# A change to a kernel

A Trainium2 kernel in raw Bass. Each change is traced through the code before it is run; then its result is given, and at the end why.

## The inputs

From the reference program:

~~~python
D_MODEL = 1024
BATCH = 1
SEQ = 512
DEPTH = 2
N_A_LAYERS = DEPTH // 2
N_B_LAYERS = DEPTH - N_A_LAYERS
SSM_EXPAND = 2
D_INNER = SSM_EXPAND * D_MODEL
SSM_HEAD_DIM = 64
SSM_HEADS = D_INNER // SSM_HEAD_DIM
SSM_GROUPS = 4
SSM_STATE = 128
CONV_WIDTH = 4
CHUNK = 256
CONV_DIM = D_INNER + 2 * SSM_GROUPS * SSM_STATE
SSM_IN_DIM = D_INNER + CONV_DIM + SSM_HEADS
MLA_HEADS = 16
QK_NOPE = 64
QK_ROPE = 32
V_HEAD = 64
Q_LORA = 384
KV_LORA = 256
ROPE_BASE = 10000.0
Q_BLOCK = 128
MLA_IN_DIM = Q_LORA + MLA_HEADS * V_HEAD
EPS = 1e-6
DEPTH_2 = 1
CHUNK_2 = 128
A_WIDTH = D_MODEL
A_HEADS = 8
A_HEAD_DIM = A_WIDTH // A_HEADS
B_WIDTH = D_MODEL
B_GROUPS = 16
B_GROUP_DIM = B_WIDTH // B_GROUPS
CONV_WIDTH_2 = 3
D_FF = ((8 * D_MODEL // 3 + 127) // 128) * 128
N_IN = 2 * A_WIDTH + 3 * B_WIDTH + 2 * D_MODEL
_drawn_inputs = setup_inputs
def setup_inputs(seed=0):
    out = dict(first_inputs(seed))
    for name, value in second_inputs(seed + 1).items():
        if name != "x":
            out[name + "_2"] = value
    return out
def setup_inputs(seed=0):
    import zlib
    import numpy as np
    out = dict(_drawn_inputs(seed))
    spreads = {}
    factors = {'g_pre': 3.906,
     'ssm_conv_b': 4.161,
     'ssm_g_out': 6.064,
     'kv_g_in': 8.0,
     'kv_g_latent': 8.0,
     'mla_g_q': 8.0,
     'g_final': 82.313,
     'sgu_norm_2': 100.375,
     'sgu_b_2': 92.041,
     'ffn2_norm_2': 20.116,
     'ssm_D': 2.926,
     'ffn1_norm_2': 8.0,
     'mix_norm_2': 3.879,
     'conv_w_2': 3.138,
     'w_proj_b_2': 3.172}
    for name, (base, spread) in spreads.items():
        noise = np.random.default_rng([zlib.crc32(name.encode()), seed]).standard_normal(out[name].shape)
        drawn = base * np.exp(spread * noise) if base else spread * noise
        out[name] = __import__('jax').numpy.asarray(drawn.astype(out[name].dtype))
    for name, factor in factors.items():
        out[name] = (out[name] * factor).astype(out[name].dtype)
    return out
~~~

## The kernel

This version passes the check below. Parts that the changes do not touch are left out, as marked.

~~~python
from collections import defaultdict
from contextlib import ExitStack
import numpy as np
import concourse.bass as bass
from concourse import mybir
F32 = mybir.dt.float32
F32R = mybir.dt.float32r
BF16 = mybir.dt.bfloat16
I32 = mybir.dt.int32
ACT = mybir.ActivationFunctionType
ALU = mybir.AluOpType
AX = mybir.AxisListType
D = 1024
S = 512
KT = D // 128
EPS = 1e-6
FT = 22
NR = 4
NS = 3
AHEAD = NS - 1
N_CONST = 16
BIG = -3.0e38
SCALE = 96 ** -0.5
MAGIC = 12582912.0
PI = float(np.float32(np.pi)) - 2e-7
OFF = [0, 512, 896, 1152]
POFF = [0, 128, 384, 768]
TOFF = [0, 512, 1024, 896]
READY = [3, 1]
MLA_ORDER = [3, 4, 5, 6, 0, 1, 2, 7, 8, 9, 10]
VECS = [("g_pre0", 8), ("g_pre1", 8), ("conv_w", 96), ("conv_b", 24), ("ssm_D", 16), ("g_out", 16),
        ("kv_g_in", 8), ("kv_g_latent", 2), ("g_q", 3), ("g_final", 8), ("ffn1_norm", 8), ("mix_norm", 8),
        ("sgu_norm", 8), ("conv_w2", 24), ("ffn2_norm", 8), ("final_norm", 8), ("dt_bias", 1), ("A_log", 1),
        ("inv", 1), ("sign", 1)]
def vec_columns():
    at, out = 0, {}
    for name, n in VECS:
        out[name] = (at, n)
        at += n
    return out, at
def conv_units(g):
    return [32 + g, 36 + g] + [16 + 4 * g + j for j in range(4)]
def pair_units():
    z, out = 0, []
    for g in range(4):
        rest = conv_units(g + 1) if g < 3 else []
        for j in range(4):
            mine = []
            for i in range(2):
                if rest and not (i == 1 and j % 2 == 1):
                    mine.append(rest.pop(0))
                else:
                    mine.append(z)
                    z += 1
            out.append(mine)
    return out
def unit_order():
    seq = [("ssm_in", 40)]
    seq += [("ssm_in", n) for n in conv_units(0)]
    for units in pair_units():
        seq += [("ssm_in", n) for n in units]
    seq += [("ssm_in", 14), ("ssm_in", 15)]
    seq += [("ssm_out_a", k) for k in range(8)]
    seq += [("ssm_out_b", n) for n in range(8)]
    seq += [("kv_down", k) for k in range(4)]
    seq += [("mla_in", n) for n in MLA_ORDER]
    seq += [("ukv_v", n) for n in range(2)]
    for g in range(4):
        seq += [("qa", g), ("qb", g)]
    seq += [("mla_out", n) for n in range(8)]
    for f in ("ffn1", "ffn2"):
        for j in range(FT):
            seq += [(f + "_in", j), (f + "_in", FT + j)]
        seq += [(f + "_out", 3 * c + n) for c in range(8) for n in range(3)]
        if f == "ffn1":
            seq += [("mix_v", n) for n in range(8)]
            seq += [("mix_in", n) for n in range(8)]
            for j in range(8):
                seq += [("mix_in", 16 + j), ("mix_in", 24 + j), ("mix_in", 8 + j)]
            for j in range(8):
                seq += [("mix_in", 32 + j), ("proj_a", j), ("mix_in", 40 + j), ("proj_b", j)]
            seq += [("mix_out", n) for n in range(8)]
    return seq
def head_steps():
    out = [[("q", 0, 0), ("k", 0, 0), ("q", 0, 1)], [("q", 0, 2), ("k", 0, 1)]]
    for g in (1, 2, 3):
        out += [[("q", g, 0), ("k", g, 0)], [("q", g, 1)], [("q", g, 2)], [("k", g, 1)]]
    return out + [[], [], []]
def ssm_steps():
    steps, due, gates, no = [], [], [], 0
    def tile(n):
        nonlocal no
        no += 1
        now = [x for x in due if x[0] <= no]
        side = []
        for x in now:
            due.remove(x)
            side.append(x[1])
            if x[1][0] == "gsum":
                due.append((no + 3, ("gscale", x[1][1])))
        mine = gates[:]
        del gates[:]
        steps.append(("tile", n, mine, side))
        for what, m in mine:
            if what == "zgate" and m % 4 == 3:
                due.append((no + 1, ("gfold", m // 4)))
# ... lines 107 to 120 left out
    def unit(n):
        tile(n)
        if n < 16:
            steps.append(("zed", n))
            gates.append(("zgate", n))
        else:
            conv(n)
# ... lines 128 to 142 left out
    for q, (one, two) in enumerate(pair_units()):
# ... lines 144 to 158 left out
def turn_pieces():
    rest, out = 2 * np.pi, []
    for _ in range(4):
        e = np.floor(np.log2(rest))
        c = np.floor(rest / 2.0 ** (e - 7)) * 2.0 ** (e - 7)
        out.append(float(c))
        rest -= c
    return out + [float(np.float32(rest))]
class Sem:
    def __init__(self, handle):
        self.h = handle
        self.n = 0
    def next(self):
        self.n += 1
        return self.h, self.n
class Chain:
    def __init__(self, handle):
        self.h = handle
        self.n = 0
    def up(self):
        self.n += 1
        return self.h
class Waits:
    def __init__(self, engine):
        self.engine = engine
        self.met = {}
    def wait_ge(self, sem, value):
        if self.met.get(sem.name, 0) < value:
            self.met[sem.name] = value
            self.engine.wait_ge(sem, value)
class Banks:
    def __init__(self):
        self.bank, self.full, self.empty, self.before, self.top = {}, {}, {}, {}, {}
    def place(self, key, bank, full, empty):
        self.bank[key], self.full[key], self.empty[key] = bank, full, empty
        self.before[key] = self.top.get(bank)
        self.top[bank] = key
class Ring:
    def __init__(self, ids):
        self.ids, self.at = ids, 0
    def next(self):
        b = self.ids[self.at % len(self.ids)]
        self.at += 1
        return b
class Squares:
    def __init__(self):
        self.slot, self.square, self.folded, self.gone = {}, {}, {}, {}
        self.n, self.turn, self.last = 0, 0, [None, None]
    def add(self, key):
        self.n += 1
        self.square[key] = self.n
        if key[1]:
            i = self.turn % 2
            self.turn += 1
            self.slot[key] = i
            self.gone[key] = self.last[i]
            self.last[i] = key
    def fold(self, key):
        self.folded[key] = len(self.folded) + 1
def build(nc, dr, out):
    with ExitStack() as top:
        build_in(nc, dr, out, top)
def build_in(nc, dr, out, top):
    def sem(name):
        return top.enter_context(nc.semaphore(name))
    def sb(name, shape, dt=F32, stack=top):
        return stack.enter_context(nc.sbuf_tensor(name, shape, dt))
    raw = [sb(f"raw{i}", [128, 1024]) for i in range(NR)]
    wr = [sb(f"wr{i}", [128, 1024], F32R) for i in range(NS)]
    wl = [sb(f"wl{i}", [128, 1024], F32R) for i in range(NS)]
    XR = sb("XR", [128, KT, S], F32R)
    XL = sb("XL", [128, KT, S], F32R)
    H = sb("H", [128, KT, S])
    SQ = [sb(f"SQ{i}", [128, S]) for i in range(2)]
    ACC = sb("ACC", [128, S])
    TB = sb("TB", [128, S])
    RS = sb("RS", [128, S])
    cols, nv = vec_columns()
    vec = sb("vec", [128, nv])
    ident = sb("ident", [128, 128])
    ones = sb("ones", [128, 128])
    identb = sb("identb", [128, 128], BF16)
    mneg = sb("mneg", [128, 128], BF16)
    SV, SS, RN, RQ, RT, RP, GV, GW, GN = [sb(n, [128, 4]) for n in ("SV", "SS", "RN", "RQ", "RT", "RP", "GV", "GW",
                                                                     "GN")]
    gain2 = sb("gain2", [128, KT])
    PB = [top.enter_context(nc.psum_tensor(f"pb{i}", [128, S], F32)) for i in range(8)]
    ph = ExitStack()
    YN = sb("YN", [128, 16, S], F32, ph)
    SZ = [sb(f"SZ{i}", [128, S], F32, ph) for i in range(2)]
    ph2 = ExitStack()
    tri = sb("tri", [128, S], F32, ph2)
    pick = sb("pick", [64, 32], F32R, ph2)
    before = sb("before", [128, 128], F32, ph2)
    U = [sb(f"U{i}", [128, S + 3], F32, ph2) for i in range(2)]
    CV = [sb(f"CV{i}", [128, S], F32, ph2) for i in range(2)]
    XD = sb("XD", [128, 4, 4, 128], F32, ph2)
    BC = sb("BC", [128, 2, S], F32, ph2)
    CB = [sb(f"CB{i}", [128, 1280], F32, ph2) for i in range(2)]
    LL = [sb(f"LL{i}", [128, 2, 1664], F32, ph2) for i in range(2)]
    CH = sb("CH", [64, S], F32R, ph2)
    HQ = sb("HQ", [128, 128], F32R, ph2)
    DT, T1, T2, T3, CM = [sb(n, [128, 128], F32, ph2) for n in ("DT", "T1", "T2", "T3", "CM")]
    DTT = sb("DTT", [128, 4, 32], F32, ph2)
    NCT = sb("NCT", [128, 4, 32], F32, ph2)
    CMT = sb("CMT", [128, 4, 32], F32, ph2)
    negA = sb("negA", [128, 1], F32, ph2)
    prior = sb("prior", [128, 1], F32, ph2)
    ph2.close()
    YR = sb("YR", [128, 16, S], F32R, ph2)
    YL = sb("YL", [128, 16, S], F32R, ph2)
    ph2.close()
    ph.close()
    CQ = sb("CQ", [128, 2, 3, S], F32R, ph)
    CK = sb("CK", [128, 2, 2, S], F32R, ph)
    SG = sb("SG", [128, 8, S], F32, ph)
    VT = sb("VT", [128, 4, 1024], F32, ph)
    QT = [sb(f"QT{i}", [128, S], F32, ph) for i in range(5)]
    KH = [sb(f"KH{i}", [128, S], F32, ph) for i in range(4)]
    PP = [sb(f"PP{i}", [128, 1280], F32, ph) for i in range(3)]
    PT = [sb(f"PT{i}", [128, 1280], F32, ph) for i in range(2)]
    TQ = sb("TQ", [128, S], F32, ph)
    RK = sb("RK", [128, S], F32, ph)
    TA = sb("TA", [128, S], F32, ph)
    TS = sb("TS", [128, S], F32, ph)
    OT = sb("OT", [128, S], F32, ph)
    st4 = [sb(f"st4{i}", [128, 4, 4], F32, ph) for i in range(3)]
    craw = [PP[0][:, 0:512], PP[0][:, 512:1024], PP[1][:, 0:512], PP[1][:, 512:1024], PP[2][:, 0:512]]
    ph.close()
    HRS, HLS, GAS, UPS = [], [], [], []
    ph = ExitStack()
    HRS.append(sb("ffn1HR", [128, FT, S], F32R, ph))
    HLS.append(sb("ffn1HL", [128, FT, S], F32R, ph))
    GAS.append([sb(f"ffn1GA{i}", [128, S], F32, ph) for i in range(2)])
    UPS.append([sb(f"ffn1UP{i}", [128, S], F32, ph) for i in range(2)])
    ph.close()
    YA = sb("YA", [128, 2, 8, S], F32R, ph)
    VG = sb("VG", [128, 4, 1024], F32, ph2)
    UG = sb("UG", [128, 8, S], F32, ph2)
    BB = sb("BB", [128, 1024], F32, ph2)
    WS = sb("WS", [128, 8, 128], F32, ph2)
    G1 = [sb(f"G1{i}", [128, S], F32, ph2) for i in range(3)]
    vs = sb("vs", [128, 4, 2], F32, ph2)
    vr = sb("vr", [128, 4], F32, ph2)
    ph2.close()
    YB = sb("YB", [128, 2, 8, S], F32R, ph)
    MG = sb("MG", [128, 2, 8, S], F32R, ph)
    C1 = TB
    TP = [sb(f"TP{i}", [128, S + 2], F32, ph) for i in range(2)]
    CW = [sb("CW", [128, S], F32, ph), ACC]
    ph.close()
    HRS.append(sb("ffn2HR", [128, FT, S], F32R, ph))
    HLS.append(sb("ffn2HL", [128, FT, S], F32R, ph))
    GAS.append([sb(f"ffn2GA{i}", [128, S], F32, ph) for i in range(2)])
    UPS.append([sb(f"ffn2UP{i}", [128, S], F32, ph) for i in range(2)])
    ph.close()
    X, Kk, C = [SZ[1][:, 128 * i:128 * i + 128] for i in range(3)]
    def col(name, i=0):
        at = cols[name][0] + i
        return vec[:, at:at + 1]
    s_raw = [sem(f"s_raw{i}") for i in range(NR)]
    s_x = [sem(f"s_x{i}") for i in range(KT)]
    s_vec, s_pos, s_bias, s_ws, s_out = sem("s_vec"), sem("s_pos"), sem("s_bias"), sem("s_ws"), sem("s_out")
    s_hi, s_lo, s_unit = sem("s_hi"), sem("s_lo"), sem("s_unit")
    s_xhi, s_xlo = sem("s_xhi"), sem("s_xlo")
    s_res = sem("s_res")
    s_sq, s_fold, s_sums, s_sv = sem("s_sq"), sem("s_fold"), sem("s_sums"), sem("s_sv")
    s_groot, s_root, s_spread, s_rs, s_vroot = [sem("s_" + n) for n in ("groot", "root", "spread", "rs", "vroot")]
    s_const, s_warm = sem("s_const"), sem("s_warm")
    a_step, v_step, g_step = Chain(sem("s_act_step")), Chain(sem("s_dve_step")), Chain(sem("s_pool_step"))
    s_dtev, s_dtabs, s_dtexp, s_dtrec, s_dtrelu, s_dt = [sem("s_dt" + n) for n in ("ev", "abs", "exp", "rec", "relu", "")]
    s_nega, s_cum, s_prior, s_pv = sem("s_nega"), sem("s_cum"), sem("s_prior"), sem("s_pv")
    s_cm, s_hq, s_chh, s_chl = sem("s_cm"), sem("s_hq"), sem("s_chh"), sem("s_chl")
    s_flip, s_nct = sem("s_flip"), sem("s_nct")
    s_u, s_conv, s_silu = sem("s_u"), sem("s_conv"), sem("s_silu")
    s_mix, s_cb, s_tok, s_xd = sem("s_mix"), sem("s_cb"), sem("s_tok"), sem("s_xd")
    s_dec, s_ll, s_mul, s_y, s_yn = sem("s_dec"), sem("s_ll"), sem("s_mul"), sem("s_y"), sem("s_yn")
    s_zed, s_zsilu, s_zg, s_ynorm = sem("s_zed"), sem("s_zsilu"), sem("s_zg"), sem("s_ynorm")
    s_yhi, s_ylo = sem("s_yhi"), sem("s_ylo")
    s_rotarg, s_sin, s_rot = sem("s_rotarg"), sem("s_sin"), sem("s_rot")
    s_craw, s_kr, s_krope, s_ckhi, s_cklo = [sem("s_" + n) for n in ("craw", "kr", "krope", "ckhi", "cklo")]
    s_cqhi, s_cqlo = sem("s_cqhi"), sem("s_cqlo")
    s_rk, s_tq, s_sg, s_sgs, s_v, s_vt = sem("s_rk"), sem("s_tq"), sem("s_sg"), sem("s_sgs"), sem("s_v"), sem("s_vt")
    s_qp, s_qe, s_qt, s_kh = sem("s_qp"), sem("s_qe"), sem("s_qt"), sem("s_kh")
    s_sc, s_low, s_exp, s_tot = sem("s_sc"), sem("s_low"), sem("s_exp"), sem("s_tot")
    s_pwd, s_pwa, s_turn, s_pt = sem("s_pwd"), sem("s_pwa"), sem("s_turn"), sem("s_pt")
# ... lines 345 to 365 left out
    def whole(name, n):
        return s_unit, unit[name, n] + 1
    def tile_x(stage, t):
        return 8 * stage + t + 1
# ... lines 370 to 380 left out
    def sq_gone(key):
        return s_fold, sq.folded[key]
# ... lines 383 to 447 left out
    def place_project(h):
        for kind, g, i in pieces[h + 1]:
            if kind == "q":
                bk.place(("q", g, i), ring.next(), (s_qp, 3 * g + i + 1), (s_qe, 2 * g + i + 1) if i < 2 else
                         (s_qt, 4 * g + 4))
            else:
                bk.place(("k", g, i), ring.next(), whole(("qa", "qb")[i], g), (s_kh, 4 * g + 2 * i + 2))
# ... lines 455 to 519 left out
    def ffn_turn(f, j):
        return () if j < READY[f] else range(j + 1) if j == READY[f] else (j,)
    def queries(h):
        return QT[h % 4 if h % 4 < 3 else 3 + h // 4 % 2]
    def width(j):
        return dr[seq[j][0]][seq[j][1]].shape[1]
# ... lines 526 to 545 left out
            e.dma_start(out[n], H[:, n, :]).then_inc(s_out, 16)
        w.wait_ge(s_out, 16 * KT)
    @block.tensor
    def _(e):
        w = Waits(e)
        n_unit = [0]
        def take(name, n):
            j = unit[name, n]
            assert j == n_unit[0]
            n_unit[0] += 1
            w.wait_ge(s_lo, j + 1)
            return wr[j % NS], wl[j % NS]
        def opened(key):
            old = bk.before[key]
            if old is not None:
                w.wait_ge(*bk.empty[old])
            return PB[bk.bank[key]]
        def three(o, r, l, xr, xl, first, last):
            e.matmul(o, r, xr, start=first, stop=False)
            e.matmul(o, r, xl, start=False, stop=False)
            return e.matmul(o, l, xr, start=False, stop=last)
        def sums(key, at=0, bank=None):
            b = "sum " + (key if bank is None else bank)
            o = opened(b) if at == 0 else PB[bk.bank[b]]
            w.wait_ge(s_fold, sq.folded[key, sizes[key] - 1])
            for i in range(4):
                m = e.matmul(o[:, at + i:at + i + 1], accs[key][:, 128 * i:128 * i + 128], ones[:, 0:1], start=True,
                             stop=True)
            m.then_inc(s_sums, 1)
        def spread(key):
            o = opened("spread " + key)
            w.wait_ge(*rooted[key])
            r4 = root_of.get(key, RN)
            for i in range(4):
                m = e.transpose(o[:, 128 * i:128 * i + 128], r4[:, i:i + 1].to_broadcast([128, 128]), ident[:, :])
            m.then_inc(s_spread, 1)
        def tile_of(key, name, n, xr, xl, k=KT, ready=None, side=None):
            o = opened(key)
            r, l = take(name, n)
            for t in range(k):
                if t == k - 1 and side is not None:
                    side()
                if ready is not None:
                    w.wait_ge(ready[0], ready[1] + t + 1)
                c = slice(128 * t, 128 * t + 128)
                m = three(o[:, :], r[:, c], l[:, c], xr[:, t, :], xl[:, t, :], t == 0, t == k - 1)
            m.then_inc(s_unit, 1)
        def ssm_side(what, *m):
            if what == "xsum":
                sums("x")
            elif what == "xscale":
                spread("x")
            elif what == "prior":
                o = opened("prior")
                w.wait_ge(s_cum, 1)
                e.matmul(o[:, 0:1], before[:, :], CM[:, 127:128], start=True, stop=True).then_inc(s_prior, 1)
            elif what == "flip":
                o = opened("flip")
                w.wait_ge(s_dt, 1)
                w.wait_ge(s_cm, 1)
                e.transpose(o[:, 0:128], DT[:, :], ident[:, :])
                e.transpose(o[:, 128:256], CM[:, :], ident[:, :]).then_inc(s_flip, 1)
            elif what == "mix":
                g, k = m
                n = S - 128 * k
                o = opened(("mix", g, k))
                w.wait_ge(s_silu, max(conv_no[32 + g], conv_no[36 + g]) + 1)
                e.matmul(o[:, 0:n], BC[:, 0, 128 * k:128 * k + 128], BC[:, 1, 128 * k:S], start=True,
                         stop=True).then_inc(s_mix, 1)
            elif what == "tok":
                t = m[0]
                o = opened(("tok", t))
                w.wait_ge(s_silu, conv_no[16 + t] + 1)
                for i in range(4):
                    f = e.transpose(o[:, 128 * i:128 * i + 128], YN[:, t, 128 * i:128 * i + 128], ident[:, :])
                f.then_inc(s_tok, 1)
            elif what == "gsum":
                sums(f"g{m[0]}")
            elif what == "gscale":
                spread(f"g{m[0]}")
        def decays(q):
            w.wait_ge(s_chh, 1)
            w.wait_ge(s_chl, 1)
            for h in (2 * q, 2 * q + 1):
                o = opened(("decay", h))
                e.matmul(o[:, :], pick[:, h:h + 1].to_broadcast([64, 128]), CH[:, :], start=True,
                         stop=True).then_inc(s_dec, 1)
        def heads(q):
            j = q % 4
            y = opened(("y", q))
            w.wait_ge(s_mul, q + 1)
            w.wait_ge(s_xd, q + 1)
            for k in range(4):
                for p in range(2):
                    m = e.matmul(y[64 * p:64 * p + 64, 128 * k:S], XD[:, k, j, 64 * p:64 * p + 64],
                                 LL[q % 2][:, p, 512 * k:512 * k + S - 128 * k], start=k == 0, stop=k == 3)
            m.then_inc(s_y, 1)
        def first_mixer():
            for what, n, *more in steps:
                if what == "tile":
                    tile_of(("p", n), "ssm_in", n, XR, XL, ready=(s_xlo, 0) if n == 40 else None,
                            side=lambda: [ssm_side(*x) for x in more[1]])
                elif what == "decay":
                    decays(n)
                elif what == "y":
                    heads(n)
            for k in range(8):
                r, l = take("ssm_out_a", k)
                for t in (2 * k, 2 * k + 1):
                    w.wait_ge(s_ylo, t + 1)
                    for n in range(4):
                        o = opened(("oa", n)) if t == 0 else PB[4 + n]
                        c = slice(512 * (t % 2) + 128 * n, 512 * (t % 2) + 128 * n + 128)
                        m = three(o[:, :], r[:, c], l[:, c], YR[:, t, :], YL[:, t, :], t == 0, t == 15)
                    if t % 2 == 1:
                        m.then_inc(s_unit, 1)
                    for x in tail.get(t, ()):
                        ssm_side(*x)
            for n in range(4):
                o = opened(("ob", n))
                for u in range(2):
                    r, l = take("ssm_out_b", 2 * n + u)
                    for t in range(8):
                        c = slice(128 * t, 128 * t + 128)
                        m = three(o[:, :], r[:, c], l[:, c], YR[:, 8 * u + t, :], YL[:, 8 * u + t, :], u + t == 0,
                                  u == 1 and t == 7)
                    m.then_inc(s_unit, 1)
        def latents():
            for k in range(4):
                r, l = take("kv_down", k)
                for t in (2 * k, 2 * k + 1):
                    w.wait_ge(s_xlo, tile_x(1, t))
                    for n in range(3):
                        o = opened(("kd", n)) if t == 0 else PB[n]
                        if t == 7 and n == 2:
                            sums("kv")
                        c = slice(384 * (t % 2) + 128 * n, 384 * (t % 2) + 128 * n + 128)
                        m = three(o[:, :], r[:, c], l[:, c], XR[:, t, :], XL[:, t, :], t == 0, t == 7)
                m.then_inc(s_unit, 1)
            def side(i):
                if i == 0:
                    spread("kv")
                if i == 2:
                    sums("ck")
                if i == 4:
                    spread("ck")
                if i == 8:
                    sums("cq")
                if i == 10:
                    spread("cq")
            for i, n in enumerate(MLA_ORDER):
                tile_of(("mi", n), "mla_in", n, XR, XL, ready=(s_xlo, 16), side=lambda: side(i))
            w.wait_ge(s_cklo, 2)
            for hf in range(2):
                for i in range(4):
                    o = opened(("v", hf, i))
                    if i == 0:
                        r, l = take("ukv_v", hf)
                    tk = slice(128 * i, 128 * i + 128)
                    for t in range(2):
                        c = slice(512 * t, 512 * t + 512)
                        e.matmul(o[:, :], CK[:, 0, t, tk], r[:, c], start=t == 0, stop=False)
                        e.matmul(o[:, :], CK[:, 0, t, tk], l[:, c], start=False, stop=False)
                        m = e.matmul(o[:, :], CK[:, 1, t, tk], r[:, c], start=False, stop=t == 1)
                    m.then_inc(s_v if i < 3 else s_unit, 1)
        half = [None, None]
        def project(h):
            for kind, g, i in pieces[h + 1]:
                if kind == "q":
                    if i < 2:
                        half[:] = take(("qa", "qb")[i], g)
# ... lines 717 to 731 left out
        def scores(h):
            q, kh = queries(h), KH[h % 4]
            w.wait_ge(s_qt, h + 1)
            w.wait_ge(s_kh, h + 1)
            for i, key, at in ((3, 3, 0), (2, 2, 0), (0, 2, 384), (1, 1, 0)):
                o = opened(("sc", h, key)) if at == 0 else PB[3]
                n = 128 * (i + 1)
                e.matmul(o[:, at:at + n], q[:, 128 * i:128 * i + 128], kh[:, 0:n], start=True, stop=False)
                e.matmul(o[:, at + n - 128:at + n], identb[:, :], mneg[:, :], start=False, stop=True).then_inc(s_sc, 1)
        def turn(o, h, k, at):
            for i in range(k, 4):
                m = e.transpose(o[:, at + 128 * (i - k):at + 128 * (i - k) + 128],
                                PP[h % 3][:, POFF[i] + 128 * k:POFF[i] + 128 * k + 128], ident[:, :])
            return m
        def turn_most(h):
            w.wait_ge(s_pwd, h + 1)
            w.wait_ge(s_pwa, h + 1)
            turn(opened(("pt", h, 0)), h, 0, 0).then_inc(s_turn, 1)
            o = opened(("pt", h, 1))
            turn(o, h, 1, 0)
            turn(o, h, 3, 384).then_inc(s_turn, 1)
        def turn_rest(h):
            turn(opened(("pt", h, 2)), h, 2, 0).then_inc(s_turn, 1)
        def values(j):
            o = opened(("o", j))
            for k, piece in ((0, 1), (1, 2), (3, 2), (2, 3)):
                n = S - 128 * k
                for p in range(2):
                    h = 2 * j + p
                    w.wait_ge(s_pt, 3 * h + piece)
                    m = e.matmul(o[64 * p:64 * p + 64, 128 * k:S], VT[:, k, 64 * h:64 * h + 64],
                                 PT[p][:, TOFF[k]:TOFF[k] + n], start=k == 0, stop=k == 2)
            m.then_inc(s_val, 1)
# ... lines 765 to 791 left out
            def side(j):
                if f == 0 and j == 1:
                    sums("m1", 0, "m")
                    sums("m2", 4, "m")
                if f == 0 and j == READY[0]:
                    spread("both")
                if f == 0 and j == READY[0] + 2:
                    spread("first")
                if f == 1 and j == 0:
                    sums("f2")
                if f == 1 and j == READY[1]:
                    spread("f2")
# ... lines 804 to 816 left out
        def second_mixer():
# ... lines 818 to 834 left out
            def mix_tokens(j):
                o = opened(("mt", j))
                w.wait_ge(s_vgn, 1)
                w.wait_ge(s_ws, 16)
                for c in range(4):
                    m = e.matmul(o[:, 128 * c:128 * c + 128], VG[:, c, 128 * j:128 * j + 128], WS[:, j, :], start=True,
                                 stop=True)
                m.then_inc(s_mt, 1)
            for j in range(10):
# ... lines 844 to 858 left out
            for n in range(8):
                tile_of(("mx", n), "mix_out", n, MG[:, 0], MG[:, 1], ready=(s_mglo, 0))
        w.wait_ge(s_const, N_CONST)
        first_mixer()
        latents()
# ... lines 864 to 870 left out
    def _(e):
# ... lines 872 to 874 left out
        def hi():
            j = n_hi[0]
            n_hi[0] += 1
            if j >= len(seq) or seq[j][0] in ("qa", "qb"):
                return
            w.wait_ge(s_hi, j)
            w.wait_ge(s_raw[j % NR], 16 * (j // NR + 1))
            if j >= NS:
                w.wait_ge(s_unit, j - NS + 1)
            e.activation(wr[j % NS][:, 0:width(j)], raw[j % NR][:, 0:width(j)], ACT.Copy).then_inc(s_hi, 1)
        def square(key, src, gain=1.0):
            i = sq.slot.get(key)
            if i is None:
                e.activation(accs[key[0]][:, :], src, ACT.Square, scale=gain).then_inc(s_sq, 1)
                return
            if sq.gone[key] is not None:
                w.wait_ge(*sq_gone(sq.gone[key]))
            e.activation(SQ[i][:, :], src, ACT.Square, scale=gain).then_inc(s_sq, 1)
        def x_hi(t, src, gain):
            if gain is None:
                e.activation(XR[:, t, :], src, ACT.Copy).then_inc(s_xhi, 1)
            else:
                e.activation(XR[:, t, :], src, ACT.Copy, scale=gain).then_inc(s_xhi, 1)
# ... lines 898 to 910 left out
        def side(what, *m):
            if what == "prior":
                w.wait_ge(s_cm, 1)
                e.activation(HQ[:, :], CM[:, :], ACT.Copy).then_inc(s_hq, 1)
                w.wait_ge(s_hq, 1)
                for q in range(4):
                    o = e.activation(CH[0:32, 128 * q:128 * q + 128], HQ[32 * q:32 * q + 32, :].bitcast(F32), ACT.Copy)
                o.then_inc(s_chh, 1)
        def decays(q):
# ... lines 920 to 937 left out
        def y_hi(t):
            w.wait_ge(s_ynorm, t + 1)
            e.activation(YR[:, t, :], YN[:, t, :], ACT.Copy).then_inc(s_yhi, 1)
        def after_residual(stage, n, session, st, gain):
            w.wait_ge(s_res, 8 * stage + n + 1)
            square((session, n), H[:, n, :])
            if gain is not None:
                x_hi(n, H[:, n, :], col(gain, n))
# ... lines 946 to 1020 left out
        def turned(h, piece, b, c0, c1):
            w.wait_ge(s_turn, 3 * h + piece)
            if h >= 2:
                w.wait_ge(s_val, h // 2)
            e.activation(PT[h % 2][:, c0:c1], PB[b][:, 0:c1 - c0], ACT.Copy).then_inc(s_pt, 1)
# ... lines 1026 to 1141 left out
    def _(e):
# ... lines 1143 to 1160 left out
        def fold(*key):
            w.wait_ge(s_sq, sq.square[key])
            acc = accs[key[0]]
            if key[1] > 1:
                w.wait_ge(s_fold, sq.folded[key[0], key[1] - 1])
            i = sq.slot[key]
            e.tensor_tensor(acc[:, :], acc[:, :], SQ[i][:, :], ALU.add).then_inc(s_fold, 1)
        def x_lo(st, t, src, gain):
            w.wait_ge(s_xhi, tile_x(st, t))
            r = XR[:, t, :].bitcast(F32)
            if gain is None:
                e.tensor_tensor(XL[:, t, :], src, r, ALU.subtract).then_inc(s_xlo, 1)
            else:
                e.scalar_tensor_tensor(out=XL[:, t, :], in0=src, scalar=gain, in1=r, op0=ALU.mult,
                                       op1=ALU.subtract).then_inc(s_xlo, 1)
        def then(sem_, last):
            return sem_ if last else c.up()
# ... lines 1178 to 1191 left out
        def root(key, n=D):
            w.wait_ge(*bk.full["sum " + key])
            e.tensor_scalar(SV[:, :], PB[3][:, 0:4], 1.0 / n, EPS, ALU.mult, ALU.add).then_inc(s_sv, 1)
            w.wait_ge(s_sv, taken[key])
            newton(RN, s_root)
        def row_scale(key):
            b = bk.bank["spread " + key]
            w.wait_ge(*bk.full["spread " + key])
            e.tensor_copy(RS[:, :], PB[b][:, :]).then_inc(s_rs, 1)
        def sum_of(key, n):
            w.wait_ge(*bk.full["sum " + key])
            if key != "g0":
                w.wait_ge(s_groot, rooted[key][1] - 1)
            e.tensor_scalar(GV[:, :], PB[bk.bank["sum " + key]][:, 0:4], 1.0 / n, EPS, ALU.mult, ALU.add).then_inc(s_sv, 1)
# ... lines 1206 to 1236 left out
        def side(what, *m):
# ... lines 1238 to 1241 left out
            elif what == "prior":
# ... lines 1243 to 1249 left out
                for q in range(4):
                    o = e.tensor_copy(CH[32:64, 128 * q:128 * q + 128], T1[32 * q:32 * q + 32, :])
                o.then_inc(s_chl, 1)
            elif what == "flip":
# ... lines 1254 to 1265 left out
            elif what == "tok":
# ... lines 1267 to 1272 left out
                e.tensor_tensor(XD[:, :, j, :].rearrange("p s (a d) -> p s a d", a=2),
                                PB[bk.bank["tok", t]][:, :].rearrange("p (s a d) -> p s a d", s=4, a=2),
                                DTT[:, :, h:h + 2].unsqueeze(3).to_broadcast([128, 4, 2, 64]), ALU.mult).then_inc(s_xd, 1)
            elif what == "gfold":
                fold(f"g{m[0]}", 3)
# ... lines 1278 to 1299 left out
        def y_lo(t):
            w.wait_ge(s_yhi, t + 1)
            e.tensor_tensor(YL[:, t, :], YN[:, t, :], YR[:, t, :].bitcast(F32), ALU.subtract).then_inc(s_ylo, 1)
        def residual(stage, n, key, half=False):
            w.wait_ge(*bk.full[key])
            o = PB[bk.bank[key]]
            if half:
                e.scalar_tensor_tensor(out=H[:, n, :], in0=o[:, :], scalar=0.5, in1=H[:, n, :], op0=ALU.mult,
                                       op1=ALU.add).then_inc(s_res, 1)
            else:
                e.tensor_tensor(H[:, n, :], H[:, n, :], o[:, :], ALU.add).then_inc(s_res, 1)
        def after_residual(n, session, st, gain):
            if n >= 2:
                fold(session, n - 1)
            if gain is not None:
                x_lo(st, n, H[:, n, :], col(gain, n))
# ... lines 1316 to 1349 left out
        def first_mixer():
            for what, n, *more in steps:
# ... lines 1352 to 1369 left out
                elif what == "mul":
# ... lines 1371 to 1373 left out
                    for k in range(4):
                        d = S - 128 * k
                        x = LL[n % 2][:, :, 512 * k:512 * k + d]
                        m = e.tensor_tensor(x, x, CB[g % 2][:, OFF[k]:OFF[k] + d].unsqueeze(1).to_broadcast([128, 2, d]),
                                            ALU.mult)
                    m.then_inc(s_mul, 1)
# ... lines 1380 to 1583 left out
        def ffn(f, gain):
# ... lines 1585 to 1603 left out
            for n in range(KT):
                for _ in range(3):
                    lo()
                w.wait_ge(s_hn, 8)
                residual(2 * f + 2, n, (name, 2, n), half=True)
                after_residual(n, ("mx", "fin")[f], 5, gain)
        def second_mixer():
# ... lines 1611 to 1629 left out
            for j in range(10):
                if j < 8:
                    lo()
                if j >= 2:
# ... lines 1634 to 1638 left out
                    e.scalar_tensor_tensor(out=g1[:, :].rearrange("p (c q) -> p c q", c=4),
                                           in0=o[:, :].rearrange("p (c q) -> p c q", c=4), scalar=col("sgu_norm", k),
                                           in1=BB[:, 128 * k:128 * k + 128].unsqueeze(1).to_broadcast([128, 4, 128]),
                                           op0=ALU.mult, op1=ALU.add).then_inc(s_g1, 1)
                    w.wait_ge(s_g1, k + 1)
# ... lines 1644 to 1654 left out
            m.then_inc(c.up(), 1)
            w.wait_ge(c.h, c.n)
            for j in range(8):
                i = j % 2
                mid, cw = TP[i][:, 1:S + 1], CW[i][:, :]
                lo()
                w.wait_ge(*bk.full["c1", j])
                e.tensor_tensor(C1[:, :], PB[bk.bank["c1", j]][:, :], RS[:, :], ALU.mult).then_inc(s_c1, 1)
                lo()
                w.wait_ge(s_c1, j + 1)
                w.wait_ge(*bk.full["mid", j])
                e.tensor_tensor(mid, PB[bk.bank["mid", j]][:, :], C1[:, :], ALU.mult).then_inc(s_mid, 1)
                w.wait_ge(s_mid, j + 1)
                e.tensor_tensor(mid, mid, RS[:, :], ALU.mult).then_inc(c.up(), 1)
                w.wait_ge(c.h, c.n)
                e.tensor_scalar(cw, TP[i][:, 0:S], col("conv_w2", 3 * j), None, ALU.mult).then_inc(c.up(), 1)
                for k in (1, 2):
                    w.wait_ge(c.h, c.n)
                    e.scalar_tensor_tensor(out=cw, in0=TP[i][:, k:k + S], scalar=col("conv_w2", 3 * j + k), in1=cw,
                                           op0=ALU.mult, op1=ALU.add).then_inc(c.up(), 1)
                lo()
                w.wait_ge(c.h, c.n)
                e.tensor_tensor(cw, cw, RS[:, :], ALU.mult).then_inc(c.up(), 1)
                w.wait_ge(c.h, c.n)
                w.wait_ge(*bk.full["cw", j])
                e.tensor_tensor(cw, cw, PB[bk.bank["cw", j]][:, :], ALU.mult).then_inc(s_cwx, 1)
                w.wait_ge(s_ybhi, j + 1)
                e.tensor_tensor(YB[:, 1, j, :], cw, YB[:, 0, j, :].bitcast(F32), ALU.subtract).then_inc(s_yblo, 1)
            for j in range(8):
                for p in range(2):
                    x = (CW if p == 0 else TP)[j % 2][:, 0:S]
                    i = 2 * j + p + 1
                    lo()
                    w.wait_ge(*bk.full["e", j, p])
                    e.tensor_tensor(x, PB[bk.bank["e", j, p]][:, :], RS[:, :], ALU.mult).then_inc(s_e, 1)
                    lo()
                    w.wait_ge(*bk.full["proj", j, p])
                    w.wait_ge(s_es, i)
                    e.tensor_tensor(x, x, PB[bk.bank["proj", j, p]][:, :], ALU.mult).then_inc(s_proj, 1)
                m = CW[j % 2][:, :]
                w.wait_ge(s_proj, 2 * j + 2)
                e.tensor_tensor(m, m, TP[j % 2][:, 0:S], ALU.add).then_inc(s_mg, 1)
                w.wait_ge(s_mghi, j + 1)
                e.tensor_tensor(MG[:, 1, j, :], m, MG[:, 0, j, :].bitcast(F32), ALU.subtract).then_inc(s_mglo, 1)
            for n in range(8):
                lo()
                residual(3, n, ("mx", n))
                after_residual(n, "f2", 6, "ffn2_norm")
        e.memset(RQ[:, :], 0.0).then_inc(s_warm, 1)
        lo()
        w.wait_ge(s_vec, 16)
        w.wait_ge(s_const, N_CONST)
        for i in range(2):
            e.memset(U[i][:, 0:3], 0.0).then_inc(c.up(), 1)
        for t in range(KT):
            x_lo(0, t, H[:, t, :], col("g_pre0", t))
        lo()
        lo()
        for t in range(1, KT):
            fold("x", t)
        w.wait_ge(a_step.h, 1)
        e.tensor_scalar(negA[:, :], negA[:, :], -1.0, None, ALU.mult).then_inc(c.up(), 1)
        first_mixer()
        latents()
        attention()
        ffn(0, "mix_norm")
        second_mixer()
        ffn(1, None)
        fold("fin", 7)
        root("fin")
        w.wait_ge(*bk.full["spread fin"])
        for n in range(KT):
            e.scalar_tensor_tensor(out=H[:, n, :], in0=H[:, n, :], scalar=col("final_norm", n), in1=PB[3][:, :],
                                   op0=ALU.mult, op1=ALU.mult).then_inc(s_fin, 1)
    @block.gpsimd
    def _(e):
        w = Waits(e)
        c = g_step
        e.memset(ident[:, :], 0.0).then_inc(s_const, 1)
        e.memset(ones[:, :], 1.0).then_inc(s_const, 1)
        e.memset(tri[:, :], 1.0).then_inc(s_const, 1)
        e.memset(identb[:, :], 0.0).then_inc(s_const, 1)
        e.memset(before[:, :], 0.0).then_inc(s_const, 1)
        e.memset(mneg[:, :], 0.0).then_inc(s_const, 1)
        e.memset(pick[:, :].bitcast(F32), 0.0).then_inc(s_const, 1)
        w.wait_ge(s_const, 7)
        e.affine_select(out=ident[:, :], in_=ident[:, :], compare_op=ALU.not_equal, fill=1.0, base=0,
                        pattern=[[-1, 128]], channel_multiplier=1).then_inc(s_const, 1)
        e.affine_select(out=identb[:, :], in_=identb[:, :], compare_op=ALU.not_equal, fill=1.0, base=0,
                        pattern=[[-1, 128]], channel_multiplier=1).then_inc(s_const, 1)
        e.affine_select(out=tri[:, :], in_=tri[:, :], compare_op=ALU.is_ge, fill=0.0, base=0, pattern=[[1, S]],
                        channel_multiplier=-1).then_inc(s_const, 1)
        for i, d in enumerate((32, 64, 96)):
            if i:
                w.wait_ge(s_const, 10 + i)
            e.affine_select(out=before[:, :], in_=before[:, :], compare_op=ALU.not_equal, fill=1.0, base=-d,
                            pattern=[[1, 128]], channel_multiplier=-1).then_inc(s_const, 1)
        e.affine_select(out=mneg[:, :], in_=mneg[:, :], compare_op=ALU.is_ge, fill=BIG, base=0, pattern=[[-1, 128]],
                        channel_multiplier=1).then_inc(s_const, 1)
        e.affine_select(out=pick[:, :], in_=pick[:, :].bitcast(F32), compare_op=ALU.not_equal, fill=1.0, base=0,
                        pattern=[[-1, 32]], channel_multiplier=1).then_inc(s_const, 1)
        w.wait_ge(s_const, 15)
        e.affine_select(out=pick[:, :], in_=pick[:, :].bitcast(F32), compare_op=ALU.not_equal, fill=1.0, base=-32,
                        pattern=[[-1, 32]], channel_multiplier=1).then_inc(s_const, 1)
        def mul(o, a, b):
            w.wait_ge(c.h, c.n)
            e.tensor_tensor(o[:, :], a[:, :], b[:, :], ALU.mult).then_inc(c.up(), 1)
        w.wait_ge(s_dtrec, 1)
        e.tensor_tensor(T1[:, :], T1[:, :], T3[:, :], ALU.mult).then_inc(c.up(), 1)
        mul(T2, T1, T1)
        w.wait_ge(c.h, c.n)
        e.tensor_scalar(T3[:, :], T2[:, :], 1.0 / 13, None, ALU.mult).then_inc(c.up(), 1)
        for k in range(5, 0, -1):
            w.wait_ge(c.h, c.n)
            e.tensor_scalar(T3[:, :], T3[:, :], 1.0 / (2 * k + 1), None, ALU.add).then_inc(c.up(), 1)
            mul(T3, T3, T2)
        w.wait_ge(c.h, c.n)
        e.tensor_scalar(T3[:, :], T3[:, :], 1.0, 2.0, ALU.add, ALU.mult).then_inc(c.up(), 1)
        mul(T3, T3, T1)
        w.wait_ge(s_dtrelu, 1)
        w.wait_ge(c.h, c.n)
        e.tensor_tensor(DT[:, :], T3[:, :], DT[:, :], ALU.add).then_inc(s_dt, 1)
        for key, dst in (("g0", GN), ("g1", GN), ("g2", GN), ("g3", GN), ("ck", RT), ("cq", GN)):
            w.wait_ge(s_sv, taken[key])
            if key in ("g1", "g2", "g3"):
                w.wait_ge(s_spread, spreads[key])
            e.tensor_scalar(dst[:, :].bitcast(I32), GV[:, :].bitcast(I32), -0.5, float(0x5F3759DF), ALU.mult,
                            ALU.add).then_inc(c.up(), 1)
            for i in range(3):
                w.wait_ge(c.h, c.n)
                e.tensor_tensor(GW[:, :], dst[:, :], dst[:, :], ALU.mult).then_inc(c.up(), 1)
                mul(GW, GW, GV)
                w.wait_ge(c.h, c.n)
                e.tensor_scalar(GW[:, :], GW[:, :], -0.5, 1.5, ALU.mult, ALU.add).then_inc(c.up(), 1)
                w.wait_ge(c.h, c.n)
                e.tensor_tensor(dst[:, :], dst[:, :], GW[:, :], ALU.mult).then_inc(s_groot if i == 2 else c.up(), 1)
        for j in range(unit["qa", 0], unit["qb", 3] + 1):
            w.wait_ge(s_lo, j)
            w.wait_ge(s_hi, j + 1)
            e.tensor_tensor(wl[j % NS][:, 0:width(j)], raw[j % NR][:, 0:width(j)],
                            wr[j % NS][:, 0:width(j)].bitcast(F32), ALU.subtract).then_inc(s_lo, 1)
def lhs_tiles(w, cols):
    k = w.shape[0] // 128
    w = w[:, cols].reshape(k, 128, -1, 128)
    return np.ascontiguousarray(w.transpose(2, 1, 0, 3)).reshape(w.shape[2], 128, k * 128)
def rows_of(w, width):
    k = w.shape[0] // 256
    w = w.reshape(k, 2, 128, w.shape[1] // width, width)
    return np.ascontiguousarray(w.transpose(3, 0, 2, 1, 4)).reshape(-1, 128, 2 * width)
def lay_out(inputs):
    z = {n: np.asarray(a) for n, a in inputs.items()}
    f = {}
    w = z["ssm_w_in"][0]
    dtc = np.tile(np.arange(5120, 5152), 4)
    f["ssm_in"] = lhs_tiles(w, np.concatenate([np.arange(5120), dtc]))
    w = z["ssm_w_out"][0]
    f["ssm_out_a"] = rows_of(w[:, 0:512], 512)
    f["ssm_out_b"] = np.ascontiguousarray(
        lhs_tiles(w, np.arange(512, 1024)).reshape(4, 128, 2, 1024).transpose(0, 2, 1, 3)).reshape(8, 128, 1024)
    rope = np.arange(256, 288)
    swap = np.concatenate([np.arange(272, 288), np.arange(256, 272)])
    f["kv_down"] = rows_of(z["kv_w_down"][:, np.concatenate([np.arange(256), rope, rope, rope, swap])], 384)
    f["mla_in"] = lhs_tiles(z["mla_w_in"][0], np.arange(1408))
    up = z["kv_w_up"].reshape(256, 16, 128)
    f["ukv_v"] = rows_of(np.ascontiguousarray(up[:, :, 64:]).reshape(256, 1024), 512)
    base = np.arange(16)[:, None] * 96
    at = []
    for g in range(4):
        last = base[4 * g + 3] + np.arange(96)
        for i in range(3):
            at += [base[4 * g + i] + np.arange(96), last[32 * i:32 * i + 32]]
    q = lhs_tiles(z["mla_w_uq"][0], np.concatenate(at)).reshape(4, 3, 128, 384)
    k = lhs_tiles(np.ascontiguousarray(up[:, :, 0:64]).reshape(256, 1024), np.arange(1024)).reshape(4, 2, 128, 256)
    f["qa"] = np.concatenate([q[:, 0], k[:, 0]], 2)
    f["qb"] = np.concatenate([q[:, 1], q[:, 2], k[:, 1]], 2)
    f["mla_out"] = lhs_tiles(z["mla_w_out"][0], np.arange(1024))
    for n in ("ffn1", "ffn2"):
        f[n + "_in"] = lhs_tiles(z[n + "_w_in_2"][0], np.arange(44 * 128))
        f[n + "_out"] = lhs_tiles(z[n + "_w_out_2"][0], np.arange(1024))
    w = z["w_in_2"][0]
    f["mix_v"] = rows_of(w[:, 1024:2048], 512)
    f["mix_in"] = lhs_tiles(w, np.concatenate([np.arange(1024), np.arange(2048, 7168)]))
    f["proj_a"] = lhs_tiles(z["w_proj_a_2"][0], np.arange(1024))
    f["proj_b"] = lhs_tiles(z["w_proj_b_2"][0], np.arange(1024))
    f["mix_out"] = lhs_tiles(z["w_out_2"][0], np.arange(1024))
    f["x"] = np.ascontiguousarray(z["x"][0].T).reshape(8, 128, 512)
    f["positions"] = np.repeat(np.ascontiguousarray(z["positions"]).reshape(4, 128), 32, axis=0)
    f["sgu_b"] = np.ascontiguousarray(z["sgu_b_2"][0].reshape(1, 1024))
    f["sgu_w"] = np.ascontiguousarray(z["sgu_w_2"][0].transpose(2, 0, 1))
    def fold(a):
        return a.reshape(-1, 128).T
    freq = np.arange(16, dtype=np.float32) * np.float32(2)
    inv = np.tile(np.float32(10000.0) ** (-freq / np.float32(32)), 8)
    sign = np.tile(np.repeat(np.float32([-1.0, 1.0]), 16), 4)
    parts = {
# ... lines 1850 to 1857 left out
        "dt_bias": np.tile(z["ssm_dt_bias"][0], 4)[:, None], "A_log": np.tile(z["ssm_A_log"][0], 4)[:, None],
# ... lines 1859 to 1862 left out
def program(nc, f):
    dr = {}
    for n, a in f.items():
        dt = I32 if n == "positions" else F32
        dr[n] = nc.dram_tensor("in_" + n, a.shape, dt, kind="ExternalInput").ap()
    out = nc.dram_tensor("out_0", (8, 128, 512), F32, kind="ExternalOutput").ap()
    for n in ("ffn1_out", "ffn2_out"):
        dr[n] = Units(dr[n])
    dr["sgu_b"] = dr["sgu_b"].to_broadcast([128, 1024])
    build(nc, dr, out)
class Units:
    def __init__(self, ap):
        self.ap = ap
    def __getitem__(self, n):
        return self.ap[n // 3][:, 1024 * (n % 3):min(1024 * (n % 3) + 1024, 2816)]
def kernel(**inputs):
    import concourse.bacc as _bacc
    from concourse.bass_utils import run_bass_kernel_spmd as _run
    f = lay_out(inputs)
    nc = _bacc.Bacc("TRN2", target_bir_lowering=False, num_devices=1)
    program(nc, f)
    r = _run(nc, [{"in_" + n: a for n, a in f.items()}], core_ids=[0])
    got = r.results[0]["out_0"]
    return np.ascontiguousarray(got.reshape(1024, 512).T).reshape(1, 512, 1024)
~~~

## The check

Each version is built for the chip and then run in the instruction-level simulator with its race detector on. The run must end, and the outputs must be finite and agree with the reference within bounds. A version can fail by a data race, a semaphore race, a deadlock, NaN or inf, wrong values, a read of memory that it has not written, or a refusal by the build. The simulator fills memory that was never written with NaN and refuses most reads of bytes that still belong to an earlier tile. The race detector takes semaphore waits and drains, with what follows from them, as order. Queue order serves between TensorE's matmuls and transposes, except in the row-tile case below; on another engine it does not order a compute instruction's write after an earlier compute instruction's read, whatever the distance. It also counts as data races, when nothing orders them, two engines on one PSUM bank and 32-partition quadrant, reads included; two matmuls from different row tiles of one tiling mode into one bank and quadrant; and two Pool instructions in which different Q7 cores both read or both write the same 16 partitions, the cores being counted from each operand's start partition. A wait on an engine's compute instruction covers its earlier compute instructions. Most reads of SBUF or PSUM bytes last written under another tensor's name are refused, padding included.

## Change 1, to the kernel above

~~~diff
--- before.py
+++ after.py
@@ -18,7 +18,7 @@
 NR = 4
 NS = 3
 AHEAD = NS - 1
-N_CONST = 16
+N_CONST = 17
 BIG = -3.0e38
 SCALE = 96 ** -0.5
 MAGIC = 12582912.0
@@ -248,7 +248,7 @@
     SZ = [sb(f"SZ{i}", [128, S], F32, ph) for i in range(2)]
     ph2 = ExitStack()
     tri = sb("tri", [128, S], F32, ph2)
-    pick = sb("pick", [64, 32], F32R, ph2)
+    pick = sb("pick", [128, 32], F32R, ph2)
     before = sb("before", [128, 128], F32, ph2)
     U = [sb(f"U{i}", [128, S + 3], F32, ph2) for i in range(2)]
     CV = [sb(f"CV{i}", [128, S], F32, ph2) for i in range(2)]
@@ -256,7 +256,7 @@
     BC = sb("BC", [128, 2, S], F32, ph2)
     CB = [sb(f"CB{i}", [128, 1280], F32, ph2) for i in range(2)]
     LL = [sb(f"LL{i}", [128, 2, 1664], F32, ph2) for i in range(2)]
-    CH = sb("CH", [64, S], F32R, ph2)
+    CH = sb("CH", [128, S], F32R, ph2)
     HQ = sb("HQ", [128, 128], F32R, ph2)
     DT, T1, T2, T3, CM = [sb(n, [128, 128], F32, ph2) for n in ("DT", "T1", "T2", "T3", "CM")]
     DTT = sb("DTT", [128, 4, 32], F32, ph2)
@@ -628,7 +628,7 @@
             w.wait_ge(s_chl, 1)
             for h in (2 * q, 2 * q + 1):
                 o = opened(("decay", h))
-                e.matmul(o[:, :], pick[:, h:h + 1].to_broadcast([64, 128]), CH[:, :], start=True,
+                e.matmul(o[:, :], pick[:, h:h + 1].to_broadcast([128, 128]), CH[:, :], start=True,
                          stop=True).then_inc(s_dec, 1)
         def heads(q):
             j = q % 4
@@ -1737,7 +1737,8 @@
         e.memset(before[:, :], 0.0).then_inc(s_const, 1)
         e.memset(mneg[:, :], 0.0).then_inc(s_const, 1)
         e.memset(pick[:, :].bitcast(F32), 0.0).then_inc(s_const, 1)
-        w.wait_ge(s_const, 7)
+        e.memset(CH[:, :].bitcast(F32), 0.0).then_inc(s_const, 1)
+        w.wait_ge(s_const, 8)
         e.affine_select(out=ident[:, :], in_=ident[:, :], compare_op=ALU.not_equal, fill=1.0, base=0,
                         pattern=[[-1, 128]], channel_multiplier=1).then_inc(s_const, 1)
         e.affine_select(out=identb[:, :], in_=identb[:, :], compare_op=ALU.not_equal, fill=1.0, base=0,
@@ -1746,14 +1747,14 @@
                         channel_multiplier=-1).then_inc(s_const, 1)
         for i, d in enumerate((32, 64, 96)):
             if i:
-                w.wait_ge(s_const, 10 + i)
+                w.wait_ge(s_const, 11 + i)
             e.affine_select(out=before[:, :], in_=before[:, :], compare_op=ALU.not_equal, fill=1.0, base=-d,
                             pattern=[[1, 128]], channel_multiplier=-1).then_inc(s_const, 1)
         e.affine_select(out=mneg[:, :], in_=mneg[:, :], compare_op=ALU.is_ge, fill=BIG, base=0, pattern=[[-1, 128]],
                         channel_multiplier=1).then_inc(s_const, 1)
         e.affine_select(out=pick[:, :], in_=pick[:, :].bitcast(F32), compare_op=ALU.not_equal, fill=1.0, base=0,
                         pattern=[[-1, 32]], channel_multiplier=1).then_inc(s_const, 1)
-        w.wait_ge(s_const, 15)
+        w.wait_ge(s_const, 16)
         e.affine_select(out=pick[:, :], in_=pick[:, :].bitcast(F32), compare_op=ALU.not_equal, fill=1.0, base=-32,
                         pattern=[[-1, 32]], channel_multiplier=1).then_inc(s_const, 1)
         def mul(o, a, b):
~~~

### Trace

1. The hunks, in the diff's order.
- `N_CONST` goes from 16 to 17; PE and DVE wait `s_const >= N_CONST` at their start.
- `pick` grows from [64, 32] to [128, 32], F32R.
- `CH` grows from [64, S] to [128, S], F32R.
- The `decays` matmul broadcasts `pick[:, h:h + 1]` to [128, 128], so it contracts over 128 partitions of `pick` and `CH`; banks `("decay", h)` and `s_dec` are unchanged.
- Pool gains `e.memset(CH[:, :].bitcast(F32), 0.0).then_inc(s_const, 1)`; the wait goes from 7 to 8.
- The wait in the `before` loop goes from `10 + i` to `11 + i`.
- The wait before the second `pick` select goes from 15 to 16.

2. Counting `s_const`. Memsets: `ident` 1, `ones` 2, `tri` 3, `identb` 4, `before` 5, `mneg` 6, `pick` 7, `CH` 8. The wait for 8 covers all eight. Selects: `ident` 9, `identb` 10, `tri` 11, `before` i=0 gives 12. At i=1 the wait is 11+1 = 12, then count 13; at i=2 the wait is 13, then count 14. `mneg` gives 15, the first `pick` select 16, the wait is 16, the second `pick` select 17. This equals the new `N_CONST`.

3. Can a different increment meet one of these waits? All increments come from the Pool block. At each Pool wait (8, 12, 13, 16) the value equals the number of increments issued so far, so only the full set meets it. The wait for 17 is the total. No threshold lies inside a group of unordered increments that was not covered before.

4. Space. Both tensors keep their bytes per partition: `pick` 32 × 4 = 128 B, `CH` 512 × 4 = 2048 B. Only the partition count changes, so no row grows.

5. What does `pick` hold on 128 partitions? The memset zeroes all of it. The first select has base 0, pattern [-1, 32], multiplier 1: the value p − j is 0 at p = j, which fills 1.0 at (j, j) for j in 0..31. The second has p − j − 32, which fills (j + 32, j). For p in 64..127, p − j ≥ 33 and p − j − 32 ≥ 1, so both selects copy the input and those rows stay 0. Column h holds ones at h and h + 32 only: h=0 gives rows 0 and 32, h=17 rows 17 and 49, h=31 rows 31 and 63.

6. What does the matmul read from `CH`? Rows 0..31 come from ScalarE (`CH[0:32, 128 * q:128 * q + 128]`, `s_chh`), rows 32..63 from VectorE (`CH[32:64, ...]`, `s_chl`), q = 0..3 covering all 512 columns. Rows 64..127 are written only by the new memset, under the name `CH`, with 0.0. The product adds 0 × 0 for 64 more rows, so `out[m, s] = CH[h, s] + CH[h + 32, s]` as before. No unwritten byte and no NaN enters. The output is [128, 512] fp32, one bank, with `start=True, stop=True`.

7. Is the memset ordered before its readers and the later writers?
- PE: `w.wait_ge(s_const, N_CONST)` precedes `first_mixer()`, and 17 includes the memset.
- DVE: `w.wait_ge(s_const, N_CONST)` precedes its `first_mixer()`, so the `tensor_copy` into `CH[32:64]` follows the memset.
- ScalarE: its start is left out. The printed write follows `w.wait_ge(s_cm, 1)`. The increment of `s_cm` is left out too. It marks `CM` after `s_prior`, which PE raises after its `s_const` wait; PE's `flip` also waits for it. The link rests on an unseen line, and no printed line breaks it.

8. Q7 cores. The `CH` memset follows the `pick` memset with no wait; they write different tensors, both from partition 0, so core k serves partitions 16k..16k+15 in both. The next Pool instruction sits behind the wait for 8. The widened `pick` selects also start at partition 0, so the check's rule on different cores over the same 16 partitions is not met.

9. Row tiles. The old matmul used 64 rows; the new one uses all 128 rows from partition 0, like its neighbours in `tile_of` and `heads`. The tile position follows the operands' start partition, 0 for both. No new pair of row tiles arises, and `opened(("decay", h))` still guards the bank.

10. Is the dtype of the new write legal for an operand of an F32R matmul? `CH[:, :]` is the moving operand as F32R. Every printed writer of such an operand writes it as F32R: `wr`, `wl`, `XR`, `XL`, `YR`, `YL`, `MG`, and the two writers of `CH`. The `.bitcast(F32)` view appears on reads. The Trainium skill, "DMA: Bandwidth & Descriptors", states that a float32r destination of a DMA always counts as a cast; it does not speak of engine writes.

11. Does the `pick` memset show that a plain F32 write is accepted? `e.memset(pick[:, :].bitcast(F32), 0.0)` is followed by two selects with `out=pick[:, :]`, which rewrite every element as F32R. The last writer of each byte that the matmul reads from `pick` therefore has an F32R output. The selects use `in_=pick[:, :].bitcast(F32)` with an F32R output, which fits a rule on the last writer.

12. `CH` differs. Rows 0..63 are rewritten as F32R by ScalarE and VectorE. Rows 64..127 are never rewritten: their last and only writer is a memset through an F32 view, and the F32R matmul consumes them. This is the one new case in the change. Would the build refuse it? The Trainium skill does not say. Two facts bear on it. First, `pick` already has an F32 memset among its writers and builds, so a check by tensor name over all writers that objects to such a memset would have refused the passing kernel; only a check by byte range on the last writer could separate the two cases. Second, 0.0 needs no rounding, so a check on values finds nothing to object to, and the result is unaffected. The printed lines do not establish a refusal.

13. Stale names. `CH` lies in the first `ph2` group and is written at the start. `YR` and `YL`, which later take that space, are written by their own producers before they are read; the wider `CH` changes none of their addresses, by step 4. The new rows 64..127 of `pick` and `CH` are last read by `decays`, the same instruction that last read rows 0..63, so the order towards later writers of those bytes is the one already in place.

14. Weighing. The semaphore counts close exactly (steps 2 and 3), the values are unchanged (steps 5 and 6), and the PE and DVE orders close on printed waits. No fault is certain. The possible ones, by which would be met first: a build refusal over the F32 memset feeding the F32R matmul (step 12), then a write-after-write race between the memset and ScalarE's copy into `CH[0:32]` (step 7). The riskiest new access is the matmul's read of `CH[64:128]`; it is closed by the new memset and by PE's `w.wait_ge(s_const, N_CONST)` at 17. The forecast is a pass.

Verdict before the run: it passes the check (chance of passing: 80 in 100).

### Result

The version passed the check. It also gave the right result on a Trainium2 chip.

## Why change 1 passed

A near version failed with a data race:

~~~text
RaceCondition: Serialization hazard (Pool instruction with Q7 core 4 writing SBUF partitions 64-79 then Pool instruction with Q7 core 0 writing SBUF partitions 64-79): the earlier instruction is Pool instruction #11 and engine Pool is only synchronized with Pool instructions through #4 when the current instruction issues; two Q7 cores both reading, or both writing, the same 16 SBUF partitions at the same time can corrupt data and hang the Pool engine (seen on trn2 hardware). Make the Pool engine wait for the earlier instruction's completion before it issues the current one.
Earlier instruction:
[cut]
~~~

From that version to this one:

~~~diff
--- before.py
+++ after.py
@@ -1738,5 +1738,5 @@
         e.memset(mneg[:, :], 0.0).then_inc(s_const, 1)
         e.memset(pick[:, :].bitcast(F32), 0.0).then_inc(s_const, 1)
-        e.memset(CH[64:128, :].bitcast(F32), 0.0).then_inc(s_const, 1)
+        e.memset(CH[:, :].bitcast(F32), 0.0).then_inc(s_const, 1)
         w.wait_ge(s_const, 8)
         e.affine_select(out=ident[:, :], in_=ident[:, :], compare_op=ALU.not_equal, fill=1.0, base=0,
~~~

The weak spot is the new Pool memset, which follows seven other memsets with no wait. `e.memset(CH[:, :].bitcast(F32), 0.0)` starts at partition 0, as they all do, so core 4 writes partitions 64-79 in each of them.

The near version zeroed only `CH[64:128, :]`. The check counts Q7 cores from the operand's start partition, so core 0 wrote partitions 64-79 while core 4 of an earlier instruction could still be writing them. The message names that instruction as #11, with Pool synchronized only through #4. Seven memsets fill #5 to #11, so it is likely the widened `pick` memset. The first Pool wait, `w.wait_ge(s_const, 8)`, comes after both.

This rule comes from the check and the message. The Trainium skill, "GPSIMD Engine Reference", agrees that consecutive Pool instructions are no barrier between cores. The message puts partitions 64-79 on core 4 for the earlier instruction, and on core 0 for the slice that starts at partition 64. The near version on a chip: not run.

The full memset also writes rows 0-63. VectorE's `w.wait_ge(s_const, N_CONST)` at 17 orders its copy into `CH[32:64]` after it. The same wait on PE orders the matmul, whose rows 64-127 add 0 × 0.

The trace in hindsight. Step 8 decided it: both memsets start at partition 0. Step 14 ranked the matmul's read as riskiest, while the near version broke at the memset's start partition.

Step 10 is false in "Every printed writer of such an operand writes it as F32R": `pick` is such an operand and its memset writes through `.bitcast(F32)`, as step 11 then notes.

Step 7 rested on left-out lines: its account of `s_cm` following `s_prior` was a guess. The run settles both open doubts: the build accepted the F32 memset feeding the F32R matmul, and the detector found no race with ScalarE's copy into `CH[0:32]`.

To carry over. When a Pool instruction is added beside other Pool instructions with no wait between them, compare the start partitions of their operands: a write to a slice from partition 64 next to writes from partition 0 that reach those partitions counts as two Q7 cores on the same 16 partitions, even on different tensors.
